# A change to a kernel

A Trainium2 kernel in raw Bass. Each change is traced through the code before it is run; then its result is given, and at the end why.

## The inputs

From the reference program:

~~~python
D_MODEL = 1024
BATCH = 1
SEQ = 256
DEPTH = 2
HEAD_DIM = 64
A_HEADS = D_MODEL // (4 * HEAD_DIM)
A_VDIM = 2 * HEAD_DIM
B_HEADS = D_MODEL // (2 * HEAD_DIM)
C_HEADS = D_MODEL // HEAD_DIM
Q_BLOCK = 128
N_GROUPS = 4
EXPERTS_PER_GROUP = 4
N_EXPERTS = N_GROUPS * EXPERTS_PER_GROUP
TOP_K = 2
D_EXPERT = D_MODEL
MOE_BLOCK = 128
EPS = 1e-6
N_EVEN = (DEPTH + 1) // 2
N_ODD = DEPTH // 2
kernel_name = 'hybrid_diff_stickbreak_fox_hmoe'
_drawn_inputs = setup_inputs
def setup_inputs(seed: int = 0) -> dict:
    key = jax.random.key(seed)
    ks = iter(jax.random.split(key, 32))
    nrm = lambda shape, scale: jax.random.normal(next(ks), shape, jnp.float32) * scale
    gain = lambda shape: 1.0 + nrm(shape, 0.02)
    d = D_MODEL
    return {
        'x': nrm((BATCH, SEQ, d), 1.0),
        'norm_mix_g': gain((DEPTH, d)),
        'norm_ffn_g': gain((DEPTH, d)),
        'ab_w_in': nrm((N_EVEN, d, 3 * d), d ** -0.5),
        'a_q_gain': gain((N_EVEN, HEAD_DIM)),
        'a_k_gain': gain((N_EVEN, HEAD_DIM)),
        'a_lam_q1': nrm((N_EVEN, HEAD_DIM), 0.1),
        'a_lam_k1': nrm((N_EVEN, HEAD_DIM), 0.1),
        'a_lam_q2': nrm((N_EVEN, HEAD_DIM), 0.1),
        'a_lam_k2': nrm((N_EVEN, HEAD_DIM), 0.1),
        'a_subln_g': gain((N_EVEN, A_VDIM)),
        'ab_w_out': nrm((N_EVEN, d, d), d ** -0.5),
        'c_w_in': nrm((N_ODD, d, 3 * d + C_HEADS), d ** -0.5),
        'c_b_f': jax.random.uniform(next(ks), (N_ODD, C_HEADS), jnp.float32, 2.0, 5.0),
        'c_q_gain': gain((N_ODD, HEAD_DIM)),
        'c_k_gain': gain((N_ODD, HEAD_DIM)),
        'c_w_out': nrm((N_ODD, d, d), d ** -0.5),
        'moe_w_group': nrm((DEPTH, d, N_GROUPS), d ** -0.5),
        'moe_b_group': nrm((DEPTH, N_GROUPS), 0.01),
        'moe_w_router': nrm((DEPTH, d, N_EXPERTS), d ** -0.5),
        'moe_b_router': nrm((DEPTH, N_EXPERTS), 0.01),
        'moe_w_gate': nrm((DEPTH, N_EXPERTS, d, D_EXPERT), d ** -0.5),
        'moe_w_up': nrm((DEPTH, N_EXPERTS, d, D_EXPERT), d ** -0.5),
        'moe_w_down': nrm((DEPTH, N_EXPERTS, D_EXPERT, d), D_EXPERT ** -0.5),
    }
def setup_inputs(seed=0):
    import zlib
    import numpy as np
    out = dict(_drawn_inputs(seed))
    spreads = {}
    factors = {'a_lam_k2': 3.506,
     'c_q_gain': 8.0,
     'c_k_gain': 5.213,
     'moe_b_group': 4.358,
     'moe_b_router': 5.781}
    for name, (base, spread) in spreads.items():
        noise = np.random.default_rng([zlib.crc32(name.encode()), seed]).standard_normal(out[name].shape)
        drawn = base * np.exp(spread * noise) if base else spread * noise
        out[name] = __import__('jax').numpy.asarray(drawn.astype(out[name].dtype))
    for name, factor in factors.items():
        out[name] = (out[name] * factor).astype(out[name].dtype)
    return out
~~~

## The kernel

This version passes the check below. Parts that the changes do not touch are left out, as marked.

~~~python
import math
from contextlib import ExitStack
import concourse.bass as bass
from concourse import mybir
F32 = mybir.dt.float32
F32R = mybir.dt.float32r
BF16 = mybir.dt.bfloat16
I32 = mybir.dt.int32
ALU = mybir.AluOpType
ACT = mybir.ActivationFunctionType
AX_X = mybir.AxisListType.X
P = 128
D = 1024
T = 256
NT = T // P
NC = D // P
HALF = D // 2
SUB = NC // 2
COLS = 512
UNITS = 6
UNIT = SUB * D
HD = 64
A_HEADS, B_HEADS, C_HEADS = 4, 8, 16
JOBS = 8
N_GROUPS, PER_GROUP = 4, 4
N_EXPERTS = N_GROUPS * PER_GROUP
# ... lines 27 to 40 stand in the diff
NEG = -1e30
SW = 3 * P
LAYERS = 2
LAM_INIT = 0.8 - 0.6 * math.exp(-0.3 * 0)
STEPS = 2 * UNITS
# ... lines 46 to 49 left out
ODD_UNITS = [("norm", 0), ("norm", 4), ("norm", 8), ("norm", 12), ("v", 0), ("v", HALF)]
# ... lines 51 to 56 stand in the diff
            return ctx.enter_context(nc.semaphore(f"{name}_{layer}"))
        self.rsq_in = shared["rsq_in"]
        self.rsq_guess = shared["rsq_guess"]
# ... lines 60 to 65 stand in the diff
        self.ht_ready = shared["ht_ready"]
        self.proj_psum = shared["proj_psum"]
        self.proj_out = shared["proj_out"]
        self.o_psum = shared["o_psum"]
        self.o_ready = shared["o_ready"]
        self.scores_psum = shared["scores_psum"]
        self.exp_done = shared["exp_done"]
        self.squared = shared["squared"]
# ... lines 74 to 98 left out
        self.unit_loaded = [sem(f"unit_loaded{u}") for u in range(RING + 1)]
        self.unit_used = [sem(f"unit_used{u}") for u in range(RING + 1)]
        if layer % 2 == 0:
            self.b_ln = sem("b_ln")
            self.o_squared = sem("o_squared")
            self.o_sumsq = sem("o_sumsq")
            self.sub_spread = sem("sub_spread")
            self.sub_applied = sem("sub_applied")
# ... lines 107 to 112 left out
def trunk(nc, x, norm_mix_g, norm_ffn_g, ab_w_in, a_q_gain, a_k_gain, a_lam_q1, a_lam_k1, a_lam_q2,
          a_lam_k2, a_subln_g, ab_w_out, c_w_in, c_b_f, c_q_gain, c_k_gain, c_w_out, moe_w_group,
          moe_b_group, moe_w_router, moe_b_router, moe_w_gate, moe_w_up, moe_w_down, out):
    with ExitStack() as ctx:
        def sb(name, shape, dt=F32):
            return ctx.enter_context(nc.sbuf_tensor(name, shape, dt))
        def sem(name):
            return ctx.enter_context(nc.semaphore(name))
# ... lines 121 to 132 stand in the diff
        assert hT_at - hn_at == 4 * NT * D and 4 * (NT * D + NC * T) == 4 * UNIT
# ... lines 134 to 143 stand in the diff
        v_sb = sb("v_sb", [P, NT, D])
# ... lines 145 to 148 left out
        ring[OVER_V] = nc.alloc_sbuf_tensor_at("ring_over_v", [P, UNIT], F32, offset=v_at)
# ... lines 150 to 183 left out
        lam_prod = probs_flat[:, SW + 4 * HD:SW + 6 * HD].rearrange("p (a b) -> p a b", a=2)
        lam_s = sb("lam_s", [P, 4])
# ... lines 186 to 205 left out
        rt = v_flat[:, 64:64 + 14 * NT * 4].rearrange("p (k t n) -> p k t n", k=14, t=NT)
# ... lines 207 to 230 left out
        bank = [ctx.enter_context(nc.psum_tensor(f"bank{i}", [P, COLS], F32)) for i in range(8)]
        ACC, GATE, UP, Y, MISC = bank[0:4], bank[4], bank[5], bank[6], bank[7]
        O_BANK, SUM_BANK = bank[6], bank[7]
# ... lines 234 to 242 left out
        router_loaded = sem("router_loaded")
# ... lines 244 to 271 stand in the diff
        for i in range(LAYERS):
# ... lines 273 to 275 left out
        ROUTER, FORGET, WIN = 16 * 12, 16 * 9, 16 * 2
        w_in = [ab_w_in[0], c_w_in[0]]
        w_out = [ab_w_out[0], c_w_out[0]]
        norm_steps = [sum(2 for k, _ in units if k == "norm") for units in PLAN]
        SUBLN, SUB_AT = 4, JOBS - 2
        def is_b(layer, job):
            return layer == 0 and job >= A_HEADS
# ... lines 283 to 287 left out
        def out_bank(layer, q):
            return bank[(5, 4, 2, 3)[q] if layer == 0 else 2 + q]
        def rows(w):
            return w.rearrange("(h p s) n -> h p s n", h=2, s=SUB)
        def whole(layer, u):
# ... lines 293 to 302 stand in the diff
            return job + max(0, job - A_HEADS) if layer == 0 else 2 * job
# ... lines 304 to 306 left out
        def squares_by(layer, which):
            counts = (("mix", NT if layer == 0 else 2 * NT), ("ffn0", 2), ("ffn1", 2))
            n = 3 * NT * layer
            for name, count in counts:
                n += count
                if name == which:
# ... lines 313 to 325 stand in the diff
        def spread(column, shape):
# ... lines 327 to 338 left out
        def _(sp):
            for t in range(NT):
                sp.dma_start(x_sb[:, t, :], x[0, t * P:(t + 1) * P, :]).then_inc(x_loaded, 16)
            def load(dst, src, signal):
# ... lines 343 to 356 stand in the diff
                sp.dma_start(ring[slot][:, :], src).then_inc(layers[layer].unit_loaded[slot], 16)
# ... lines 358 to 362 left out
# ... lines 363 to 368 stand in the diff
# ... lines 369 to 384 left out
            for g in range(3):
                load(b_f[32 * g:32 * g + C_HEADS, :], c_b_f[0].rearrange("(p a) -> p a", a=1),
                     forget_loaded)
                for h in range(2):
                    load(wf3[:, SUB * h:SUB * (h + 1), 32 * g:32 * g + C_HEADS],
# ... lines 390 to 409 stand in the diff
                                          max_val=ROUNDS * N_EXPERTS // QUAD - 1)
                with sp.Fori(0, last_quad) as quad:
# ... lines 412 to 418 stand in the diff
                        else:
                            sp.wait_ge(s.unit_used[slot], quad * USES[slot] + USES[slot])
# ... lines 421 to 433 stand in the diff
                else:
                    sp.wait_ge(rest_out, 2 * (LAYERS - 1) + q - 1)
# ... lines 436 to 491 left out
        def _(act):
# ... lines 493 to 498 left out
            def sum_squares(s, t):
                act.activation(qk_flat[:, D * t:D * (t + 1)], x_sb[:, t, :], ACT.Square,
# ... lines 501 to 513 stand in the diff
                act.activation(root_y[0:r, c0:c1], root_ln[0:r, c0:c1], ACT.Exp, scale=-0.5
                               ).then_inc(s.rsq_guess, 1)
# ... lines 516 to 556 left out
            def second(layer, j):
# ... lines 558 to 569 left out
                if j >= 2:
                    act.wait_ge(s.o_psum, JOBS * layer + j - 1)
                act.activation(pT[:, 2 * (j % 2), :], bank[0][:, 0:SW], ACT.Copy).then_inc(s.pt_act, 1)
# ... lines 573 to 582 stand in the diff
# ... lines 583 to 603 left out
                for j in range(STEPS):
# ... lines 605 to 607 left out
                    if layer > 0 and j == 0:
                        weights_high(layer, 1, (1,))
                    elif j % 2 == 0 and j // 2 + 1 < UNITS:
                        weights_high(layer, j // 2 + 1)
                    if j == 0:
                        act.wait_ge(of_token_psum, layer + 1)
                        act.activation(of_token, SUM_BANK[:, :], ACT.Copy).then_inc(of_token_ready, 1)
                    if kind == "norm":
                        act.wait_ge(s.proj_out, STEPS * layer + j + 1)
# ... lines 617 to 619 left out
                        act.activation(squares[done % 2],
# ... lines 621 to 646 stand in the diff
                                       ).then_inc(squares_summed, 1)
                    if t == 1:
                        act.wait_ge(parts_psum, NT * layer + 1)
# ... lines 650 to 663 stand in the diff
                                          max_val=ROUNDS * N_EXPERTS // QUAD - 1)
# ... lines 665 to 674 stand in the diff
                for q in (2, 3):
                    act.wait_ge(s.scattered, scattered_all(last_quad, q))
# ... lines 677 to 679 left out
        def _(dve):
# ... lines 681 to 719 left out
            def mix_root_out(layer):
# ... lines 721 to 732 left out
                last.then_inc(s.hn_ready, 1)
            def mixed_and_normed(layer):
# ... lines 735 to 741 stand in the diff
                    dve.wait_ge(squares_summed, squares_by(layer, f"ffn{t}"))
                    stt(xs, ssq[:, 2 * t:2 * t + 1], D * EPS, ssq[:, 2 * t + 1:2 * t + 2], ALU.add,
                        ALU.add).then_inc(s.rsq_in, 1)
                def norm_out(t):
# ... lines 746 to 749 left out
                    stt(ys, tmp, 1.5, ys, ALU.add, ALU.mult).then_inc(s.hn_ready, 1)
# ... lines 751 to 759 stand in the diff
                add(3)
# ... lines 761 to 765 left out
            def make_tables():
# ... lines 767 to 774 left out
# ... lines 775 to 781 stand in the diff
                        ).then_inc(tables_made, 1)
# ... lines 783 to 843 left out
            def tokens_low(layer):
                for h in range(2):
                    part = slice(SUB * h, SUB * (h + 1))
                    dve.wait_ge(tokens_high, 2 * layer + h + 1)
                    tt(h_low[:, part, :], hT[:, part, :], h_high[:, part, :].bitcast(F32),
                       ALU.subtract).then_inc(tokens_low_made, 1)
            def weights_low(layer, u):
                s = layers[layer]
# ... lines 852 to 859 stand in the diff
# ... lines 860 to 878 left out
            def first_of(row_max, values, out_ap):
# ... lines 880 to 883 left out
                own(tt(out_ap, d, spread(rt[:, 5, :, 0:1], [P, NT, 4]), ALU.is_equal))
# ... lines 885 to 891 stand in the diff
                               b_rt[:, layer, :], ALU.mult, ALU.add)
# ... lines 893 to 916 left out
                for t in range(NT):
                    last = stt(chosen_bf[:, t].rearrange("p (g e) -> p g e", g=N_GROUPS),
                               rt[:, 8, t:t + 1, :].to_broadcast([P, N_GROUPS, PER_GROUP]), 2.0,
# ... lines 920 to 926 stand in the diff
                        chosen_bf[:, :, :], ALU.add, ALU.mult))
# ... lines 928 to 938 left out
                own(tt(rt[:, 11], rt[:, 10], rt[:, 9], ALU.subtract))
# ... lines 940 to 950 stand in the diff
                tt(rt[:, 3], rt[:, 9], spread(rt[:, 13, :, 2:3], [P, NT, 4]), ALU.mult)
# ... lines 952 to 982 left out
            for layer in range(LAYERS):
# ... lines 984 to 993 left out
                for j in range(STEPS):
# ... lines 995 to 1019 left out
                    if j == STEPS - 1:
                        first(layer, 0)
# ... lines 1022 to 1027 stand in the diff
                    else:
# ... lines 1029 to 1053 left out
                for i in range(JOBS + 2):
# ... lines 1055 to 1064 left out
                        root_out(s, roots_before(layer, "sub"), P, 0, T).then_inc(s.root_done, 1)
# ... lines 1066 to 1077 stand in the diff
                route(layer)
                make_give(layer, 0)
                dve.wait_ge(slots_ready, layer + 1)
                last_quad = dve.value_load(last_quads[0:1, layer:layer + 1],
                                          min_val=N_EXPERTS // QUAD - 1,
                                          max_val=ROUNDS * N_EXPERTS // QUAD - 1)
                with dve.Fori(0, last_quad + 1) as quad:
                    for k in range(QUAD):
                        make_take(layer, turns(quad, k + 1))
                        dve.wait_ge(s.gate_exp, turns(quad, k + 1))
                        ts(sig, sig, 1.0, None, ALU.add).then_inc(s.gate_step, 1)
                        dve.wait_ge(s.gate_step, quad * (2 * QUAD) + (2 * k + 1))
                        nc.vector.reciprocal(sig, sig).then_inc(s.gate_step, 1)
# ... lines 1091 to 1097 stand in the diff
                        nc.vector.tensor_copy(hidT, UP[:, :].rearrange("p (s t) -> p s t", s=SUB)
                                              ).then_inc(s.hidT_ready, 1)
                        dve.wait_ge(s.giveT_psum, turns(quad, k + 1))
# ... lines 1101 to 1108 left out
        def _(pe):
            mm = nc.tensor.matmul
            def tokens_across(layer, n, groups, first_bank):
                s = layers[layer]
                for g in groups:
                    t, h = g // 2, g % 2
                    if n == 0 and layer == 0:
                        pe.wait_ge(x_loaded, 16 * NT)
                    elif n == 0 and t == 0:
                        pe.wait_ge(layers[layer - 1].moe_out, h + 1)
# ... lines 1119 to 1125 stand in the diff
                    last.then_inc(s.ht_psum, 1)
# ... lines 1127 to 1230 left out
            for layer in range(LAYERS):
# ... lines 1232 to 1265 left out
                def first_scores():
# ... lines 1267 to 1273 stand in the diff
                for j in range(STEPS):
# ... lines 1275 to 1278 left out
                    if j == 1:
                        pe.wait_ge(consts_made, CONSTS)
                        pe.wait_ge(s.hn_ready, (NT + 1) * layer + 1)
                        for k in range(2):
                            last = mm(SUM_BANK[:, T * k:T * (k + 1)],
                                      slide_all[:, 31:32].to_broadcast([P, P]),
# ... lines 1285 to 1295 stand in the diff
                        pe.wait_ge(tokens_high, 2 * layer + 2)
# ... lines 1297 to 1330 left out
                    last.then_inc(s.proj_psum, 1)
                    if 1 <= j < normed:
                        sums(j)
# ... lines 1334 to 1345 stand in the diff
                    if SCORED <= i + 1 < JOBS:
# ... lines 1347 to 1353 left out
# ... lines 1354 to 1376 stand in the diff
# ... lines 1377 to 1385 left out
# ... lines 1386 to 1392 stand in the diff
# ... lines 1393 to 1403 left out
                for k, terms in ranks:
# ... lines 1405 to 1411 stand in the diff
# ... lines 1412 to 1417 left out
                def tokens_out(n):
                    pe.wait_ge(s.gather_out, n)
                    for c in range(SUB):
                        part = gathered_sb.rearrange("p (q s) -> p s q", s=SUB)[:, c, :]
                        last = nc.tensor.transpose(MISC[:, P * c:P * (c + 1)], part, ident[:, :])
# ... lines 1423 to 1431 stand in the diff
                                          expert_rhs(slot, k, half), start=(h == 0 and k == 0),
                                          stop=(h == 1 and k == SUB - 1))
                        last.then_inc(s.unit_used[slot], 1)
# ... lines 1435 to 1496 left out
~~~

## The check

Each version is built for the chip and then run in the instruction-level simulator with its race detector on. The run must end, and the outputs must be finite and agree with the reference within bounds. A version can fail by a data race, a semaphore race, a deadlock, NaN or inf, wrong values, a read of memory that it has not written, or a refusal by the build. The simulator fills memory that was never written with NaN and refuses most reads of bytes that still belong to an earlier tile.

## Change 1, to the kernel above

~~~diff
--- before.py
+++ after.py
@@ -27,14 +27,22 @@
 NR = N_GROUPS + N_EXPERTS
 RING = 11
 SPARE = RING
-OWN, OVER_QK, OVER_V, WOUT = range(UNITS, UNITS + 4)
+OVER_QK, OVER_V = 7, 8
+PLAIN_SLOTS = (0, 1, 2, 3, 4, 5, 6, 9, 10)
 QUAD = 4
 QUAD_UNITS = QUAD * UNITS
-LAPS = (12, 12)
-SLOT_OF_UNIT = [slot for slots in LAPS for slot in range(slots)]
-PLACES = [(slot, SLOT_OF_UNIT[:i].count(slot)) for i, slot in enumerate(SLOT_OF_UNIT)]
-assert len(PLACES) == QUAD_UNITS and LAPS[0] == RING + 1
-USES = [sum(1 for s, _ in PLACES if s == slot) for slot in range(RING + 1)]
+WIN_SLOTS = ((0, 1, 2, 3, 4, 5), (3, 4, 9, 5, 10, 6))
+HIGH_SLOTS = ((9, 10), (1, 0))
+WOUT_SLOTS = ((6, 0), (2, 3))
+WOUT_HIGH_SLOTS = ((1, 2), (4, 9))
+def lap_of(win, high, wout, wout_high):
+    return (win[3], win[4], high[0], win[5], high[1], OVER_QK, OVER_V, wout[0], wout_high[0],
+            wout[1], wout_high[1], SPARE)
+LAP = tuple(lap_of(*slots) for slots in zip(WIN_SLOTS, HIGH_SLOTS, WOUT_SLOTS, WOUT_HIGH_SLOTS))
+assert all(sorted(lap) == list(range(RING + 1)) for lap in LAP)
+LAPS = QUAD_UNITS // (RING + 1)
+PLACES = [[(lap[i % (RING + 1)], i // (RING + 1)) for i in range(QUAD_UNITS)] for lap in LAP]
+USES = [LAPS] * (RING + 1)
 SLOTS = 64
 ROUNDS = T // SLOTS
 EPS = 1e-6
@@ -51,6 +59,7 @@
 PLAN = [EVEN_UNITS, ODD_UNITS]
 SPREAD_FROM, SPREAD_TO, SPREAD_AT = (7, 9), (11, 11), (0, 2)
 SCORED, ACROSS = 3, (1, 0)
+WOUT_STEPS = (5, 7)
 class LayerSignals:
     def __init__(self, nc, ctx, layer, shared):
         def sem(name):
@@ -60,6 +69,9 @@
         self.hn_ready = shared["hn_ready"]
         self.w_high = shared["w_high"]
         self.w_low = shared["w_low"]
+        self.wout_high = shared["wout_high"]
+        self.wout_low = shared["wout_low"]
+        self.out_high = shared["out_high"]
         self.out_psum = shared["out_psum"]
         self.x_mixed = shared["x_mixed"]
         self.ht_psum = shared["ht_psum"]
@@ -121,12 +133,11 @@
         def rounded(name, shape, at):
             return nc.alloc_sbuf_tensor_at(name, shape, F32R, offset=at)
         ring, ring_at = [None] * (RING + 1), [None] * (RING + 1)
-        for slot in (*range(UNITS), OWN, WOUT, WOUT + 1):
+        for slot in PLAIN_SLOTS:
             ring[slot] = sb(f"ring{slot}", [P, UNIT])
             ring_at[slot] = nc.sbuf_base - 4 * UNIT
         x_sb = sb("x_sb", [P, NT, D])
         hn = sb("hn", [P, NT, D])
-        oT = hn[:, :, :].rearrange("p a (b t) -> p (a b) t", t=T)
         hn_at = nc.sbuf_base - 4 * NT * D
         hT = sb("hT", [P, NC, T])
         hT_at = nc.sbuf_base - 4 * NC * T
@@ -134,10 +145,11 @@
         ring[SPARE] = nc.alloc_sbuf_tensor_at("ring_spare", [P, UNIT], F32, offset=hn_at)
         h_high = rounded("h_high", [P, NC, T], hn_at)
         h_low = rounded("h_low", [P, NC, T], hT_at)
-        w_low = [rounded(f"w_low{u}", [P, NC, COLS], ring_at[u]) for u in range(UNITS)]
-        w_high = [rounded(f"w_high{i}", [P, NC, COLS], ring_at[WOUT + i])
-                  for i in range(2)]
-        o_squares = hT[:, 0:A_HEADS, :]
+        rounded_in = {slot: rounded(f"rounded{slot}", [P, NC, COLS], ring_at[slot])
+                      for slot in PLAIN_SLOTS}
+        o_high, o_low = h_high, h_low
+        o_rows = hT[:, 0:A_HEADS, :]
+        o_squares = hn[:, :, :].rearrange("p a (b t) -> p (a b) t", t=T)[:, 0:A_HEADS, :]
         qkT = sb("qkT", [P, 16, T])
         qkT_at = nc.sbuf_base - 4 * 16 * T
         ring[OVER_QK] = nc.alloc_sbuf_tensor_at("ring_over_qk", [P, UNIT], F32, offset=qkT_at)
@@ -244,28 +256,24 @@
         forget_loaded = sem("forget_loaded")
         forget_zeroed = sem("forget_zeroed")
         tables_made = sem("tables_made")
-        lam_sums = sem("lam_sums")
         lam_exp = sem("lam_exp")
         out_stored = sem("out_stored")
         rest_out = sem("rest_out")
         of_token_psum = sem("of_token_psum")
         of_token_ready = sem("of_token_ready")
-        wout_loaded = sem("wout_loaded")
+        wout_loaded = [sem(f"wout_loaded{h}") for h in range(2)]
         logits_psum = sem("logits_psum")
         parts_psum = sem("parts_psum")
         parts_ready = sem("parts_ready")
         rt_shift = sem("rt_shift")
         rt_exp = sem("rt_exp")
-        rt_gap = sem("rt_gap")
-        rt_gap_exp = sem("rt_gap_exp")
         chosen = sem("chosen")
         squares_summed = sem("squares_summed")
         slots_ready = sem("slots_ready")
         tokens_high = sem("tokens_high")
         tokens_low_made = sem("tokens_low_made")
-        rank_psum = sem("rank_psum")
         shared = {name: sem(name) for name in (
-            "squared", "rsq_in", "rsq_guess", "hn_ready", "w_high", "w_low",
+            "wout_high", "wout_low", "out_high", "squared", "rsq_in", "rsq_guess", "hn_ready", "w_high", "w_low",
             "out_psum", "x_mixed", "ht_psum", "ht_ready",
             "proj_psum", "proj_out", "o_psum", "o_ready", "scores_psum", "exp_done")}
         layers = []
@@ -293,10 +301,20 @@
             return layer == 0 and u == 0
         def split(layer, u):
             return u if layer == 0 else UNITS - 1 + u + 1
-        def win_view(u):
-            return ring[u][:, :].rearrange("p (c n) -> p c n", c=NC)
-        def wout_view(h):
-            return ring[WOUT + h][:, :].rearrange("p (c n) -> p c n", n=D)
+        def by_columns(slot):
+            return ring[slot][:, :].rearrange("p (c n) -> p c n", c=NC)
+        def win_view(layer, u):
+            return by_columns(WIN_SLOTS[layer][u])
+        def w_low(layer, u):
+            return rounded_in[WIN_SLOTS[layer][u]]
+        def w_high(layer, u):
+            return rounded_in[HIGH_SLOTS[layer][u % 2]]
+        def wout_view(layer, h):
+            return by_columns(WOUT_SLOTS[layer][h])
+        def wout_low(layer, h):
+            return rounded_in[WOUT_SLOTS[layer][h]]
+        def wout_high(layer, h):
+            return rounded_in[WOUT_HIGH_SLOTS[layer][h]]
         def expert_rhs(u, s, half):
             return ring[u][:, s * D + HALF * half:s * D + HALF * (half + 1)]
         def maps_before(layer, job):
@@ -313,13 +331,13 @@
                     return n
         def scattered_all(quad, q):
             return quad * (4 * QUAD) + (4 * (QUAD - 1) + q + 1)
-        def place(k, u):
-            return PLACES[UNITS * k + u]
+        def place(layer, k, u):
+            return PLACES[layer][UNITS * k + u]
         def turns(quad, k):
             return quad * QUAD + k
-        def used(s, quad, k, u):
-            slot, lap = place(k, u)
-            return s.unit_used[slot], quad * USES[slot] + (lap + 1)
+        def used(layer, quad, k, u):
+            slot, lap = place(layer, k, u)
+            return layers[layer].unit_used[slot], quad * USES[slot] + (lap + 1)
         def spread_by(layer, j):
             groups, first = norm_steps[layer], SPREAD_FROM[layer]
             return min(groups, max(0, -(-groups * (j - first + 1) // (SPREAD_TO[layer] - first))))
@@ -343,14 +361,13 @@
                 sp.dma_start(dst, src).then_inc(signal, 16)
             def load_win(layer, u):
                 for h in range(2):
-                    sp.dma_start(win_view(u)[:, SUB * h:SUB * (h + 1), :],
+                    sp.dma_start(win_view(layer, u)[:, SUB * h:SUB * (h + 1), :],
                                  rows(w_in[layer])[h, :, :, COLS * u:COLS * (u + 1)]
-                                 ).then_inc(layers[layer].unit_loaded[u], 16)
-            def load_wout(layer):
-                for h in range(2):
-                    sp.dma_start(wout_view(h), w_out[layer].rearrange("(h c p) n -> h p c n", h=2,
-                                                                      p=P)[h]
-                                 ).then_inc(wout_loaded, 16)
+                                 ).then_inc(layers[layer].unit_loaded[WIN_SLOTS[layer][u]], 16)
+            def load_wout(layer, h):
+                sp.dma_start(wout_view(layer, h),
+                             w_out[layer].rearrange("(c p) n -> p c n", p=P)[:, :, HALF * h:HALF * (h + 1)]
+                             ).then_inc(wout_loaded[h], 16)
             def load_unit(layer, slot, u, e):
                 w = (moe_w_gate, moe_w_up, moe_w_down)[u // 2][layer]
                 src = w[bass.ds(e, 1)].rearrange("e (h p s) n -> (e h) p (s n)", h=2, s=SUB)[u % 2]
@@ -363,6 +380,9 @@
             load_win(0, 0)
             for u in range(1, UNITS):
                 load_win(0, u)
+            load_wout(0, 0)
+            sp.wait_ge(layers[0].proj_psum, 2)
+            load_wout(0, 1)
             for i, (q, k) in enumerate(((a_q_gain, a_k_gain), (c_q_gain, c_k_gain))):
                 for j, g in enumerate((q, k)):
                     for m in range(2):
@@ -390,20 +410,26 @@
                          rows(c_w_in[0])[h, :, :, 3 * D:3 * D + C_HEADS], forget_loaded)
             for layer in range(LAYERS):
                 s = layers[layer]
-                for u in range(UNITS):
-                    sp.wait_ge(s.proj_psum, STEPS * layer + 2 * u + 2)
-                    load_unit(layer, u, u, 0)
-                load_wout(layer)
-                load_unit(layer, OWN, OWN - UNITS, 1)
+                if layer > 0:
+                    sp.wait_ge(s.proj_psum, STEPS * layer + 2)
+                    load_wout(layer, 1)
+                def load_first(i):
+                    load_unit(layer, LAP[layer][i], i % UNITS, i // UNITS)
+                for i, steps_done in enumerate((8, 10, 10, STEPS, STEPS)):
+                    sp.wait_ge(s.proj_psum, STEPS * layer + steps_done)
+                    load_first(i)
                 sp.wait_ge(s.scores_psum, 2 * JOBS * (layer + 1))
-                load_unit(layer, OVER_QK, OVER_QK - UNITS, 1)
+                load_first(5)
                 sp.wait_ge(s.o_ready, JOBS * layer + JOBS)
-                load_unit(layer, OVER_V, OVER_V - UNITS, 1)
+                load_first(6)
+                sp.wait_ge(s.out_psum, 4 * layer + 2)
+                load_first(7)
+                load_first(8)
                 sp.wait_ge(s.out_psum, 4 * layer + 4)
-                for slot in (WOUT, WOUT + 1):
-                    load_unit(layer, slot, slot - UNITS, 1)
-                sp.wait_ge(logits_psum, layer + 1)
-                load_unit(layer, SPARE, RING - UNITS, 1)
+                load_first(9)
+                load_first(10)
+                sp.wait_ge(logits_psum, 2 * layer + 1)
+                load_first(11)
                 sp.wait_ge(slots_ready, layer + 1)
                 last_quad = sp.value_load(last_quads[0:1, layer:layer + 1],
                                           min_val=N_EXPERTS // QUAD - 1,
@@ -412,7 +438,7 @@
                     first = (quad & (N_EXPERTS // QUAD - 1)) * QUAD
                     next_first = ((quad + 1) & (N_EXPERTS // QUAD - 1)) * QUAD
                     for i in [*range(RING + 1, QUAD_UNITS), *range(RING + 1)]:
-                        slot, lap = PLACES[i]
+                        slot, lap = PLACES[layer][i]
                         k, u = i // UNITS, i % UNITS
                         if i > RING:
                             sp.wait_ge(s.unit_used[slot], quad * USES[slot] + lap)
@@ -421,13 +447,17 @@
                         sp.nop(nofuse=True)
                         load_unit(layer, slot, u, (first if i > RING else next_first) + k)
                 for i in range(RING + 1, QUAD_UNITS):
-                    slot, lap = PLACES[i]
+                    slot, lap = PLACES[layer][i]
                     sp.wait_ge(s.unit_used[slot], last_quad * USES[slot] + lap)
                     load_unit(layer, slot, i % UNITS, N_EXPERTS - QUAD + i // UNITS)
                 if layer + 1 < LAYERS:
                     for u in range(UNITS):
-                        sp.wait_ge(s.unit_used[u], last_quad * USES[u] + USES[u])
+                        slot = WIN_SLOTS[layer + 1][u]
+                        sp.wait_ge(s.unit_used[slot], last_quad * USES[slot] + USES[slot])
                         load_win(layer + 1, u)
+                    slot = WOUT_SLOTS[layer + 1][0]
+                    sp.wait_ge(s.unit_used[slot], last_quad * USES[slot] + USES[slot])
+                    load_wout(layer + 1, 0)
             for q in range(4):
                 if q < 2:
                     sp.wait_ge(layers[-1].moe_out, q + 1)
@@ -501,13 +531,21 @@
                                accum_out=ssq[:, t:t + 1]).then_inc(squares_summed, 1)
             def weights_high(layer, u, halves=(0, 1)):
                 s = layers[layer]
-                act.wait_ge(s.unit_loaded[u], WIN)
+                act.wait_ge(s.unit_loaded[WIN_SLOTS[layer][u]], WIN)
                 if u >= 2:
                     act.wait_ge(s.proj_psum, STEPS * layer + 2 * (u - 1))
                 for h in halves:
                     part = slice(SUB * h, SUB * (h + 1))
-                    act.activation(w_high[u % 2][:, part, :], win_view(u)[:, part, :],
+                    act.activation(w_high(layer, u)[:, part, :], win_view(layer, u)[:, part, :],
                                    ACT.Copy).then_inc(s.w_high, 1)
+            def out_weights_high(layer, h):
+                s = layers[layer]
+                act.wait_ge(wout_loaded[h], 16 * (layer + 1))
+                act.wait_ge(s.proj_psum, STEPS * layer + 4 + 2 * h)
+                for i in range(2):
+                    part = slice(SUB * i, SUB * (i + 1))
+                    act.activation(wout_high(layer, h)[:, part, :], wout_view(layer, h)[:, part, :],
+                                   ACT.Copy).then_inc(s.wout_high, 1)
             def root_guess(s, n, r, c0, c1, scale=1.0):
                 act.wait_ge(s.rsq_in, n)
                 own(act.activation(root_ln[0:r, c0:c1], root_x[0:r, c0:c1], ACT.Ln, scale=scale))
@@ -573,10 +611,17 @@
             def output(layer, j):
                 s = layers[layer]
                 act.wait_ge(s.o_psum, JOBS * layer + j + 1)
-                act.activation(oT[:, j, :], O_BANK[:, 0:T], ACT.Copy).then_inc(s.o_ready, 1)
                 if layer == 0 and j < A_HEADS:
+                    act.activation(o_rows[:, j, :], O_BANK[:, 0:T], ACT.Copy).then_inc(s.o_ready, 1)
                     act.wait_ge(s.o_ready, JOBS * layer + j + 1)
-                    act.activation(o_squares[:, j, :], oT[:, j, :], ACT.Square
+                    act.activation(o_squares[:, j, :], o_rows[:, j, :], ACT.Square
+                                   ).then_inc(s.o_squared, 1)
+                    return
+                act.activation(o_high[:, j, :], O_BANK[:, 0:T], ACT.Copy).then_inc(s.out_high, 1)
+            def softmax_outputs_high(s):
+                for g in range(2):
+                    act.wait_ge(s.sub_applied, g + 1)
+                    act.activation(o_high[:, 2 * g:2 * g + 2, :], o_rows[:, 2 * g:2 * g + 2, :], ACT.Copy
                                    ).then_inc(s.o_squared, 1)
             for layer in range(LAYERS):
                 s = layers[layer]
@@ -621,26 +666,32 @@
                                        qkT[:, c:c + 2, :].rearrange("p a b -> p (a b)"), ACT.Square
                                        ).then_inc(s.squared, 1)
                         done += 1
+                    if j in WOUT_STEPS:
+                        out_weights_high(layer, WOUT_STEPS.index(j))
                     if j == 1 and layer == 1:
                         act.wait_ge(s.forget_abs, 1)
                         own(act.activation(forget[2], forget[1], ACT.Exp, scale=-1.0))
                         act.activation(forget[3], forget[2], ACT.Ln, bias=1.0
                                        ).then_inc(s.forget_ln, 1)
                     if layer == 0 and j == norm_steps[layer]:
-                        act.wait_ge(lam_sums, 1)
+                        act.wait_ge(tables_made, 1)
                         act.activation(lam_s[:, 2:4], lam_s[:, 0:2], ACT.Exp).then_inc(lam_exp, 1)
                 for i in range(JOBS + 2):
                     if i < JOBS:
                         exponentials(layer, i)
+                    if 2 <= i < JOBS:
+                        output(layer, i - 2)
                     if 1 <= i < JOBS + 1:
                         second(layer, i - 1)
-                    if i >= 2 and not is_b(layer, i - 2):
+                    if layer == 0 and i == JOBS:
+                        softmax_outputs_high(s)
+                    if i >= JOBS:
                         output(layer, i - 2)
                     if layer == 0 and i == SUB_AT:
                         root_guess(s, roots_before(layer, "sub"), P, 0, T)
                 for t in range(NT):
                     for h in range(2):
-                        act.wait_ge(s.x_mixed, 4 * layer + 2 * t + h + 1)
+                        act.wait_ge(s.x_mixed, 4 * layer + 2 * h + t + 1)
                         act.activation(unread[2 * t + h],
                                        x_sb[:, t, HALF * h:HALF * (h + 1)], ACT.Square,
                                        accum_out=ssq[:, 2 * t + h:2 * t + h + 1]
@@ -650,14 +701,14 @@
                         act.activation(parts[:, 0:P], MISC[:, 0:P], ACT.Copy).then_inc(parts_ready, 1)
                     root_guess(s, roots_before(layer, f"ffn{t}"), P, t, t + 1, 1.0 / D)
                     if t == 1:
-                        act.wait_ge(rt_shift, layer + 1)
+                        act.wait_ge(rt_shift, 2 * layer + 1)
                         act.activation(rt[:, 2], rt[:, 1], ACT.Exp).then_inc(rt_exp, 1)
                 def leave_gathered(n):
                     act.wait_ge(s.gathered, n)
                     act.activation(gathered_sb, MISC[:, :], ACT.Copy).then_inc(s.gather_out, 1)
                 leave_gathered(1)
-                act.wait_ge(rt_gap, layer + 1)
-                act.activation(rt[:, 12, :, 1:2], rt[:, 12, :, 0:1], ACT.Exp).then_inc(rt_gap_exp, 1)
+                act.wait_ge(rt_shift, 2 * layer + 2)
+                act.activation(rt[:, 12, :, 1:2], rt[:, 12, :, 0:1], ACT.Exp).then_inc(rt_exp, 1)
                 act.wait_ge(slots_ready, layer + 1)
                 last_quad = act.value_load(last_quads[0:1, layer:layer + 1],
                                           min_val=N_EXPERTS // QUAD - 1,
@@ -665,10 +716,10 @@
                 with act.Fori(0, last_quad + 1) as quad:
                     for k in range(QUAD):
                         now, after = turns(quad, k + 1), turns(quad, k + 2)
-                        act.wait_ge(*used(s, quad, k, 1))
+                        act.wait_ge(*used(layer, quad, k, 1))
                         act.activation(sig, GATE[:, :], ACT.Exp, scale=-1.0).then_inc(s.gate_exp, 1)
                         leave_gathered(after)
-                        act.wait_ge(*used(s, quad, k, 5))
+                        act.wait_ge(*used(layer, quad, k, 5))
                         act.activation(y, Y[:, :], ACT.Copy).then_inc(s.y_out, 1)
                 if layer + 1 < LAYERS:
                     weights_high(layer + 1, 0, (0,))
@@ -735,7 +786,7 @@
                 s = layers[layer]
                 def add(q):
                     dve.wait_ge(s.out_psum, 4 * layer + q + 1)
-                    xq = x_sb[:, q // 2, HALF * (q % 2):HALF * (q % 2 + 1)]
+                    xq = x_sb[:, q % 2, HALF * (q // 2):HALF * (q // 2 + 1)]
                     tt(xq, out_bank(layer, q)[:, :], xq, ALU.add).then_inc(s.x_mixed, 1)
                 def norm_in(t):
                     xs = root_x[:, t:t + 1]
@@ -751,9 +802,9 @@
                 dve.wait_ge(gains_loaded, GAINS)
                 add(0)
                 add(1)
+                add(2)
                 norm_in(0)
                 norm_out(0)
-                add(2)
                 leave_transposed(layer, 1, gain_ffn, (0, 1), 0)
                 nc.vector.tensor_reduce(
                     sum_parts, ident[:, :].rearrange("p (j n) -> p n j", j=4)[:, 0:NR, :], AX_X, ALU.add)
@@ -775,7 +826,7 @@
                 for m in range(2):
                     last = tt(lam_prod[:, m, :], lam_in[:, 2 * m, :], lam_in[:, 2 * m + 1, :], ALU.mult)
                 own(last)
-                nc.vector.tensor_reduce(lam_s[:, 0:2], lam_prod, AX_X, ALU.add).then_inc(lam_sums, 1)
+                nc.vector.tensor_reduce(lam_s[:, 0:2], lam_prod, AX_X, ALU.add).then_inc(tables_made, 1)
                 for h in range(A_HEADS):
                     slope = 2.0 ** (-8.0 * (h + 1) / A_HEADS)
                     stt(bias_a[:, h, :], dist, -slope, mask_causal[:, :], ALU.mult, ALU.add
@@ -852,8 +903,27 @@
                 for h in range(2):
                     part = slice(SUB * h, SUB * (h + 1))
                     dve.wait_ge(s.w_high, 2 * split(layer, u) + h - 1)
-                    tt(w_low[u][:, part, :], win_view(u)[:, part, :],
-                       w_high[u % 2][:, part, :].bitcast(F32), ALU.subtract).then_inc(s.w_low, 1)
+                    tt(w_low(layer, u)[:, part, :], win_view(layer, u)[:, part, :],
+                       w_high(layer, u)[:, part, :].bitcast(F32), ALU.subtract).then_inc(s.w_low, 1)
+            def out_weights_low(layer, h):
+                s = layers[layer]
+                for i in range(2):
+                    part = slice(SUB * i, SUB * (i + 1))
+                    dve.wait_ge(s.wout_high, 4 * layer + 2 * h + i + 1)
+                    tt(wout_low(layer, h)[:, part, :], wout_view(layer, h)[:, part, :],
+                       wout_high(layer, h)[:, part, :].bitcast(F32), ALU.subtract
+                       ).then_inc(s.wout_low, 1)
+            def output_low(layer, j):
+                s = layers[layer]
+                dve.wait_ge(s.out_high, (JOBS - A_HEADS) * layer + (j - A_HEADS if layer == 0 else j) + 1)
+                tt(o_low[:, j, :], O_BANK[:, 0:T], o_high[:, j, :].bitcast(F32), ALU.subtract
+                   ).then_inc(s.o_ready, 1)
+            def softmax_outputs_low(s):
+                for g in range(2):
+                    dve.wait_ge(s.o_squared, SUBLN + g + 1)
+                    tt(o_low[:, 2 * g:2 * g + 2, :], o_rows[:, 2 * g:2 * g + 2, :],
+                       o_high[:, 2 * g:2 * g + 2, :].bitcast(F32), ALU.subtract
+                       ).then_inc(s.sub_applied, 1)
             def forget_gate(s):
                 z, az, _, ln1, lf = forget
                 dve.wait_ge(s.forget_psum, 1)
@@ -885,7 +955,7 @@
             def route(layer):
                 s = layers[layer]
                 reduce = nc.vector.tensor_reduce
-                dve.wait_ge(logits_psum, layer + 1)
+                dve.wait_ge(logits_psum, 2 * layer + 1)
                 dve.wait_ge(s.hn_ready, (NT + 1) * (layer + 1))
                 for t in range(NT):
                     last = stt(lg[:, t, :], Y[:, COLS - NR * (t + 1):COLS - NR * t], root_y[:, t:t + 1],
@@ -920,7 +990,7 @@
                                in_group[:, t], ALU.is_lt, ALU.mult)
                 last.then_inc(chosen, 1)
                 ts(rt[:, 10], rt[:, 8], 2.0, None, ALU.is_lt)
-                dve.wait_ge(rank_psum, layer + 1)
+                dve.wait_ge(logits_psum, 2 * layer + 2)
                 dve.wait_ge(chosen, layer + 1)
                 rank = slot_of[:, :, 0:N_EXPERTS]
                 own(stt(rank, Y[:, 0:NT * N_EXPERTS].rearrange("p (t e) -> p t e", t=NT), 1.0,
@@ -940,11 +1010,11 @@
                 own(tt(rt[:, 5], rt[:, 11], rt[:, 7], ALU.mult))
                 own(reduce(rt[:, 0, :, 2:3], rt[:, 5], AX_X, ALU.add))
                 tt(rt[:, 12, :, 0:1], rt[:, 0, :, 2:3], rt[:, 0, :, 1:2], ALU.subtract
-                   ).then_inc(rt_gap, 1)
+                   ).then_inc(rt_shift, 1)
                 leave_tokens(layer, 1)
-                dve.wait_ge(rt_exp, layer + 1)
+                dve.wait_ge(rt_exp, 2 * layer + 1)
                 own(reduce(rt[:, 13, :, 0:1], rt[:, 2], AX_X, ALU.add))
-                dve.wait_ge(rt_gap_exp, layer + 1)
+                dve.wait_ge(rt_exp, 2 * layer + 2)
                 own(stt(rt[:, 13, :, 1:2], rt[:, 12, :, 1:2], 1.0, rt[:, 13, :, 0:1], ALU.add, ALU.mult))
                 own(nc.vector.reciprocal(rt[:, 13, :, 2:3], rt[:, 13, :, 1:2]))
                 own(tt(rt[:, 13, :, 3:4], rt[:, 13, :, 2:3], rt[:, 12, :, 1:2], ALU.mult))
@@ -1022,6 +1092,8 @@
                         first(layer, 1)
                         second(layer, 0)
                         first(layer, 2)
+                    if j in WOUT_STEPS:
+                        out_weights_low(layer, WOUT_STEPS.index(j))
                     dve.wait_ge(s.proj_psum, STEPS * layer + j + 1)
                     if kind == "v":
                         dst = v_sb[:, j % 2, at:at + COLS]
@@ -1066,12 +1138,12 @@
                     if layer == 0 and i == SUB_AT + 2:
                         for g in range(2):
                             dve.wait_ge(s.sub_spread, g + 1)
-                            o2 = oT[:, 2 * g:2 * g + 2, :].rearrange("p a b -> p (a b)")
+                            o2 = o_rows[:, 2 * g:2 * g + 2, :].rearrange("p a b -> p (a b)")
                             stt(o2, o2, g_sub[:, :], SUB_BANKS[g][:, :], ALU.mult, ALU.mult
                                 ).then_inc(s.sub_applied, 1)
-                    if i >= 2 and is_b(layer, i - 2):
-                        dve.wait_ge(s.o_psum, JOBS * layer + i - 1)
-                        nc.vector.tensor_copy(oT[:, i - 2, :], O_BANK[:, 0:T]).then_inc(s.o_ready, 1)
+                        softmax_outputs_low(s)
+                    if i >= 2 and (layer == 1 or is_b(layer, i - 2)):
+                        output_low(layer, i - 2)
                 mixed_and_normed(layer)
                 if layer == 0:
                     dve.wait_ge(router_loaded, ROUTER)
@@ -1091,7 +1163,7 @@
                         dve.wait_ge(s.gate_step, quad * (2 * QUAD) + (2 * k + 2))
                         tt(sig, GATE[:, :], sig, ALU.mult).then_inc(s.gate_act, 1)
                         dve.wait_ge(s.gate_act, turns(quad, k + 1))
-                        dve.wait_ge(*used(s, quad, k, 3))
+                        dve.wait_ge(*used(layer, quad, k, 3))
                         tt(hid, UP[:, :], sig, ALU.mult).then_inc(s.hid_ready, 1)
                         leave_tokens(layer, turns(quad, k + 2))
                         dve.wait_ge(s.hidT_psum, turns(quad, k + 1))
@@ -1119,7 +1191,7 @@
                     elif n == 0:
                         pe.wait_ge(rest_out, 2 * (layer - 1) + h + 1)
                     else:
-                        pe.wait_ge(s.x_mixed, 4 * layer + g + 1)
+                        pe.wait_ge(s.x_mixed, 4 * layer + 2 * h + t + 1)
                     for c in range(SUB):
                         last = nc.tensor.transpose(bank[first_bank + g][:, P * c:P * (c + 1)],
                                                    by_chunk(x_sb, t, h, c), ident[:, :])
@@ -1267,7 +1339,7 @@
                     if layer == 1:
                         pe.wait_ge(s.cum_ready, 1)
                     else:
-                        pe.wait_ge(tables_made, A_HEADS)
+                        pe.wait_ge(tables_made, 1 + A_HEADS)
                     pe.wait_ge(s.root_applied, normed)
                     scores(layer, 0)
                     scores(layer, 1)
@@ -1285,11 +1357,11 @@
                                       diagonals[:, k, :, :].rearrange("p t n -> p (t n)"),
                                       start=True, stop=True)
                         last.then_inc(of_token_psum, 1)
-                    high, low = w_high[u % 2], w_low[u]
+                    high, low = w_high(layer, u), w_low(layer, u)
                     products = [(high, h_high), (low, h_high), (high, h_low)]
                     if whole(layer, u):
-                        pe.wait_ge(s.unit_loaded[u], WIN)
-                        products = [(win_view(u), hT)]
+                        pe.wait_ge(s.unit_loaded[WIN_SLOTS[layer][u]], WIN)
+                        products = [(win_view(layer, u), hT)]
                         pe.wait_ge(s.ht_ready, 8 * layer + 2)
                     else:
                         pe.wait_ge(s.w_high, 2 * split(layer, u))
@@ -1334,12 +1406,15 @@
                 pe.wait_ge(s.proj_out, STEPS * layer + STEPS)
                 chunks = (4, 5, 0, 1, 2, 3, 6, 7) if layer == 0 else tuple(range(NC))
                 def out_products(q, n0, n1):
-                    t, h = q // 2, q % 2
+                    t, h = q % 2, q // 2
+                    if n0 == 0:
+                        pe.wait_ge(s.wout_low, 4 * layer + 2 * h + 2)
+                    high, low = wout_high(layer, h), wout_low(layer, h)
                     for n in range(n0, n1):
                         c = chunks[n]
-                        last = mm(out_bank(layer, q)[:, :], oT[:, c, P * t:P * (t + 1)],
-                                  wout_view(c // SUB)[:, c % SUB, HALF * h:HALF * (h + 1)], start=(n == 0),
-                                  stop=(n == NC - 1))
+                        for k, (w, o) in enumerate(((high, o_high), (low, o_high), (high, o_low))):
+                            last = mm(out_bank(layer, q)[:, :], o[:, c, P * t:P * (t + 1)], w[:, c, :],
+                                      start=(n == 0 and k == 0), stop=(n == NC - 1 and k == 2))
                     if n1 == NC:
                         last.then_inc(s.out_psum, 1)
                 for i in range(JOBS):
@@ -1354,23 +1429,30 @@
                 if layer == 0:
                     sub_spread(s)
                 across(layer, JOBS - 1)
-                pe.wait_ge(wout_loaded, 32 * (layer + 1))
                 pe.wait_ge(s.o_ready, JOBS * layer + JOBS - 2)
                 pe.wait_ge(s.exp_done, 2 * JOBS * layer + 2 * (JOBS - 1))
                 out_products(0, 0, 2)
                 weighted_values(layer, JOBS - 2)
                 if layer == 0:
                     pe.wait_ge(s.sub_applied, 2)
-                out_products(0, 2, NC - 2)
+                out_products(1, 0, 2)
+                if layer == 1:
+                    out_products(0, 2, 4)
                 weighted_values(layer, JOBS - 1)
-                out_products(0, NC - 2, NC - 1)
+                if layer == 0:
+                    pe.wait_ge(s.sub_applied, 4)
+                    out_products(0, 2, 4)
+                out_products(0, 4, NC - 2)
+                out_products(1, 2, NC - 2)
                 pe.wait_ge(s.o_ready, JOBS * layer + JOBS)
+                out_products(0, NC - 2, NC)
+                out_products(1, NC - 2, NC)
                 pe.wait_ge(s.exp_done, 2 * JOBS * layer + 2 * JOBS)
-                out_products(0, NC - 1, NC)
-                for q in range(1, 4):
-                    out_products(q, 0, NC)
-                    if q == 2:
-                        tokens_across(layer, 1, (0, 1), 0)
+                out_products(2, 0, NC)
+                tokens_across(layer, 1, (0,), 0)
+                out_products(3, 0, 4)
+                tokens_across(layer, 1, (1, 2), 0)
+                out_products(3, 4, NC)
                 if layer == 0:
                     pe.wait_ge(router_loaded, ROUTER)
                 def logit_parts(b, t):
@@ -1386,7 +1468,6 @@
                 def residual(q):
                     mm(ACC[q][:, :], ident[:, :], x_sb[:, q // 2, HALF * (q % 2):HALF * (q % 2 + 1)],
                        start=True, stop=False, skip_group_check=True)
-                tokens_across(layer, 1, (2,), 0)
                 logit_parts(MISC, 0)
                 tokens_across(layer, 1, (3,), 0)
                 residual(0)
@@ -1405,7 +1486,7 @@
                     for n, (w, t) in enumerate(terms):
                         last = mm(Y[:, N_EXPERTS * k:N_EXPERTS * (k + 1)], w[:, :], chosen_bf[:, t, :],
                                   start=(n == 0), stop=(n == len(terms) - 1))
-                last.then_inc(rank_psum, 1)
+                last.then_inc(logits_psum, 1)
                 residual(3)
                 def gather(n):
                     pe.wait_ge(s.take_ready, n)
@@ -1423,9 +1504,9 @@
                     last.then_inc(s.xt_psum, 1)
                 def two_halves(b, left, quad, turn, units):
                     for h, u in enumerate(units):
-                        slot, lap = place(turn, u)
+                        slot, lap = place(layer, turn, u)
                         pe.wait_ge(s.unit_loaded[slot], quad * (USES[slot] * 16)
-                                   + ((WIN if slot < UNITS else 0) + 16 * (lap + 1)))
+                                   + ((WIN if slot in WIN_SLOTS[layer] else 0) + 16 * (lap + 1)))
                         for k in range(SUB):
                             for half in range(2):
                                 last = mm(b[SLOTS * half:SLOTS * (half + 1), :], left(h, k),
~~~

### Trace

1. Hunks in order.
- Constants: `LAP`, `PLACES` and `USES` become per-layer slot tables; `WOUT_STEPS = (5, 7)`.
- Signals: shared `wout_high`, `wout_low`, `out_high`.
- SBUF: `rounded_in` views; `o_high`/`o_low` alias `h_high`/`h_low`; `o_rows` lies in hT and `o_squares` in hn.
- Semaphores: `wout_loaded` is split in two; `lam_sums`, `rt_gap`, `rt_gap_exp` and `rank_psum` merge into `tables_made`, `rt_shift`, `rt_exp` and `logits_psum`.
- SP: window, output-weight and first-expert loads move to new slots.
- ACT: `out_weights_high`, split outputs, `softmax_outputs_high`.
- DVE: `out_weights_low`, `output_low`, `softmax_outputs_low`, adds reordered.
- PE: three-term output products, q mapped to t = q % 2, h = q // 2, transposes moved.

2. Lap tables. LAP[0] = (3,4,9,5,10,7,8,6,1,0,2,11) and LAP[1] = (5,10,1,6,0,7,8,2,4,3,9,11). Each is a permutation of 0..11 and LAPS = 2. Expert unit 0 in layer 0 goes to slot 3 after `proj_psum` 8, when window unit 3 is done. Slot 9, the even high slot, is refilled after 10, when units 0, 2 and 4 are done. Slots 5 and 10 wait for 12. The expert wait adds WIN exactly for `slot in WIN_SLOTS[layer]`, and `load_win` increments those same semaphores. The counts agree.

3. Can output weights land on live windows? In layer 0, `load_wout(0, 1)` writes slot 0 after `proj_psum` 2, when unit 0 is done. `wout_high(0,0)` writes slot 1 after 4 and `wout_high(0,1)` writes slot 2 after 6. In layer 1, slot 3 is written after 12+2, slot 4 after 12+4 and slot 9 after 12+6; these held window units 0, 1 and 2. Each wait covers the last reader. SP's early wait for `proj_psum` 2 delays later loads. Whether anything before step 1 needs one of them is in left-out lines.

4. Going into layer 1, `w_high(1,0)` writes slot 1 straight after ACT's expert loop. ACT's last wait is `used(layer, quad, 3, 5)`, which is PLACES index 23, slot 11, the last unit of the quad. The Trainium skill's TensorE page says matmuls complete in program order, so slot 1 (index 20) and slot 0 (index 21) are finished too.

5. ACT and DVE around `WOUT_STEPS`, taking each loop body in printed order. ACT at step j has:
`if kind == "norm": act.wait_ge(s.proj_out, STEPS * layer + j + 1)`, the squares, `done += 1`, and only then `if j in WOUT_STEPS: out_weights_high(...)`.
DVE at step j has:
`if j in WOUT_STEPS: out_weights_low(...)`, and only then `dve.wait_ge(s.proj_psum, STEPS * layer + j + 1)` and the evacuation of that step.
Which kind is step 5? `ODD_UNITS` begins with four norm units, and each unit makes two steps (`STEPS = 2 * UNITS`, `2 * u + 2`). In layer 1, steps 0 to 7 are therefore norm, and both 5 and 7 are among them.

6. Layer 1, j = 5, with numbers. `wout_high` ends layer 0 at 4: two halves of two output-weight blocks. DVE enters `out_weights_low(1, 0)` and waits for `4 * layer + 2 * h + i + 1` = 5. Only ACT's `out_weights_high(1, 0)` can supply the fifth increment. ACT, in its own j = 5, first waits for `proj_out` 12 + 5 + 1 = 18. That count means the projection of step 5 has left PSUM into `qkT`, which ACT then squares.

7. Could another engine raise `proj_out` to 18? GpSimd has no PSUM access by the Trainium skill's PSUM page, and PE cannot read PSUM. ACT is the waiter, and its printed command after the wait reads `qkT`. DVE is left, whose printed body waits for `proj_psum` j+1 in the same iteration and then writes the destination. The norm branch with its `then_inc` is left out, but DVE cannot take step 5's data before the `proj_psum` wait that stands behind `out_weights_low`. Through step 4 DVE gives `proj_out` 17. ACT needs 18, DVE needs `wout_high` 5, and neither queue moves past its wait. The cycle does not depend on timing.

8. Does layer 0 stop earlier in the same way? `EVEN_UNITS` is left out. If step 5 or 7 there is a norm step, the same cycle closes already; otherwise layer 0 gets by, since ACT then has no `proj_out` wait in front. Either case ends in the same kind of failure.

9. Attention tail. `out_high` gains 4 in layer 0, and `output_low` waits for 4*layer plus the job offset plus 1. ACT then DVE read O_BANK, ordered by `out_high`. `o_squared` reaches 4, then 5 and 6, matching `SUBLN + g + 1`. `sub_applied` goes 1, 2, then 3, 4, and PE waits for 4 before chunk 0 of layer 0. `o_low` over `o_rows` is an exact in-place subtract. These counts fit.

10. Can the FFN transposes overwrite live `o_low`? The destination of `leave_transposed` is in left-out lines; the hT reuse makes it the place to ask. The writes for groups 0 and 1 concern t = 0, after `add(2)` has seen `out_psum` 3, so products 0 and 2 are finished. Product 3 reads `o[:, c, 128:256]`, the t = 1 half. If hT is written at its token columns, the halves are disjoint. `x_mixed` counts 2h+t+1 fit ACT and PE, and the wait for 3 before group 1 also protects bank 2 before group 2.

11. Merged counters: `rt_shift` 2L+1 then 2L+2, `rt_exp` likewise, and `logits_psum` 2L+1 for logits then 2L+2 for ranks. `tables_made` is 1 after the lambda sums and 1 + A_HEADS after the tables, and both waits were raised to match. One engine increments each.

12. Weighing. Slot tables, aliases and merged counters close on printed lines, apart from left-out parts. The cross wait at a norm step in `WOUT_STEPS` is met on every schedule: ACT holds the rounded output weights behind `proj_out`, and DVE holds `proj_out` behind the rounded output weights. The forecast is a hang, at the latest in layer 1 at step 5. The remaining doubt is the unseen norm branch on DVE.

Verdict before the run: it deadlocks (chance of passing: 10 in 100).

### Result

The version deadlocked.

~~~text
DeadlockException: Deadlock detected!
simulate(): machine quiescent with 25 timeline(s) still parked — deadlock:
  core 0 I-1877: parked on SemWait { wait: SyncWait { sync_type: semaphore, id: 129, ant_name: Some("wout_high"), wait_mode: sem_ge_imm, wait_value: Some(5), wait_reg: None }, receive_overhead_ns: 7 }
  core 0 I-351: parked on SemWait { wait: SyncWait { sync_type: semaphore, id: 142, ant_name: Some("proj_psum"), wait_mode: sem_ge_imm, wait_value: Some(20), wait_reg: None }, receive_overhead_ns: 0 }
  core 0 I-4073: parked on SemWait { wait: SyncWait { sync_type: semaphore, id: 132, ant_name: Some("squared"), wait_mode: sem_ge_imm, wait_value: Some(10), wait_reg: None }, receive_overhead_ns: 29 }
[cut]
~~~

## Trying a fix

Steps 5 to 7 found it: `wout_high` 5 is DVE's wait in layer 1, j = 5, whose supplier ACT needs `proj_out` 18 first. SP's `proj_psum` 20 follows. The list is cut before ACT. ACT must round before its `proj_out` wait; that placement also covers j = 7.

~~~diff
--- before.py
+++ after.py
@@ -658,4 +658,6 @@
                         act.wait_ge(of_token_psum, layer + 1)
                         act.activation(of_token, SUM_BANK[:, :], ACT.Copy).then_inc(of_token_ready, 1)
+                    if j in WOUT_STEPS:
+                        out_weights_high(layer, WOUT_STEPS.index(j))
                     if kind == "norm":
                         act.wait_ge(s.proj_out, STEPS * layer + j + 1)
@@ -667,6 +669,4 @@
                                        ).then_inc(s.squared, 1)
                         done += 1
-                    if j in WOUT_STEPS:
-                        out_weights_high(layer, WOUT_STEPS.index(j))
                     if j == 1 and layer == 1:
                         act.wait_ge(s.forget_abs, 1)
~~~

ACT now enters `out_weights_high(1, 0)` after `proj_out` 17 and needs only `wout_loaded[0]` 32 and `proj_psum` 16. DVE gets 5 and 6, then supplies 18. At j = 7 the block needs `proj_psum` 18, again in reach. Counts, slots and readers stay as they were. Layer 0 was passed, which covers most shared code. The risk is layer 1's tail, not yet run: `output_low` for all jobs and the earlier use of banks 2 and 3. Chance of passing: 80 in 100.

The patched version passed the check.

The run confirms that the cycle is gone and that layer 1's remaining steps, tail and end pass the check; the patched version was not run on a chip. The patch cures the fault: ACT issues the same copies ahead of the `proj_out` wait and gives up only their place behind the step's square. Moving `out_weights_low` behind DVE's evacuation would likely do too, though those lines are left out, as is the norm branch the forecast relied on.

## Why change 1 failed

The deciding rule comes from the code: two in-order queues lock when each has its wait ahead of the increment that the other needs. Before the change neither step loop held an output-weight block, so no such pair of waits existed there. The Trainium skill's page on debugging hangs lists unsatisfiable semaphore waits as a cause of hangs, so a chip would stall too (not run).

The trace in hindsight. The forecast was right, and steps 5 to 7 decided it.

Two side remarks are false, and neither touches the forecast. Step 1 calls `USES` a per-layer table, but `USES = [LAPS] * (RING + 1)` is one list for both layers. Step 11 says both waits on `tables_made` were raised: only PE's was, from `A_HEADS` to `1 + A_HEADS`, while ACT's wait moved from `lam_sums` with its value still 1. The counts agree all the same.

Step 7 rested partly on the left-out norm branch of DVE, and step 8 left layer 0 open because `EVEN_UNITS` is not printed. A parked wait for 5 settles that doubt: layer 0 had already given all four increments of `wout_high`. Step 10 rested on the left-out destination of `leave_transposed`; the patched version keeps those lines and passes. The closures in steps 2 to 4 and 9, and the merged counts of step 11, fit the patched version, which changes only the position of `out_weights_high`.

To carry over. When a helper is added to the step loops of two engines that hand data to each other, compare its position with the existing waits in both loops at the same step, for every kind of step. If one engine has it behind a wait for the other's result, and the other waits for the helper's increment before producing that result, the loops lock.
